# A change to a kernel

A Trainium2 kernel in raw Bass. Each change is traced through the code before it is run; then its result is given, and at the end why.

## The inputs

From the reference program:

~~~python
D_MODEL = 1024
BATCH = 1
SEQ = 512
DEPTH = 1
DEC_BATCH = 8
DEC_SEQ = 4
PAST_LEN = 256
PAGE_SIZE = 128
N_META = 16
EPS = 1e-6
D_FF = 2816
NH_M = 4
DH_M = D_MODEL // NH_M
D_M = NH_M * DH_M
CONV_W = 4
CHUNK_M = 64
NH_D = 8
DH_D = D_MODEL // (2 * NH_D)
DK_D = 2 * DH_D
DV_D = 2 * DH_D
D_D = NH_D * DV_D
ROT_DIM = DH_D // 4
ROPE_THETA = 500000.0
Q_BLOCK = 128
IN_WIDTHS = (D_M, D_M, NH_M, NH_M, NH_D * DK_D, NH_D * DK_D, D_D, D_MODEL, D_MODEL)
N_IN = sum(IN_WIDTHS)
kernel_name = "mlstm_diffattn_gated_hybrid_step"
~~~

The reference program's inputs, by name, type and shape:

~~~text
x_prompt: float32 [1, 512, 1024]
x_sample: float32 [8, 4, 1024]
cache_k: float32 [1, 20, 128, 8, 128]
cache_v: float32 [1, 20, 128, 8, 128]
page_table: int32 [8, 2]
state_C: float32 [1, 8, 4, 256, 256]
state_n: float32 [1, 8, 4, 256]
state_m: float32 [1, 8, 4]
state_conv: float32 [1, 8, 3, 1024]
meta_tokens: float32 [16, 1024]
ffn1_norm: float32 [1, 1024]
ffn1_w_gate: float32 [1, 1024, 2816]
ffn1_w_up: float32 [1, 1024, 2816]
ffn1_w_down: float32 [1, 2816, 1024]
mix_norm: float32 [1, 1024]
w_in: float32 [1, 1024, 7176]
conv_w: float32 [1, 4, 1024]
conv_b: float32 [1, 1024]
w_mq: float32 [1, 4, 256, 256]
w_mk: float32 [1, 4, 256, 256]
w_mv: float32 [1, 4, 256, 256]
b_igate: float32 [1, 4]
b_fgate: float32 [1, 4]
mlstm_norm: float32 [1, 4, 256]
lambda_q1: float32 [1, 64]
lambda_k1: float32 [1, 64]
lambda_q2: float32 [1, 64]
lambda_k2: float32 [1, 64]
subln: float32 [1, 128]
w_proj_a: float32 [1, 1024, 1024]
w_proj_b: float32 [1, 1024, 1024]
w_out: float32 [1, 1024, 1024]
ffn2_norm: float32 [1, 1024]
ffn2_w_gate: float32 [1, 1024, 2816]
ffn2_w_up: float32 [1, 1024, 2816]
ffn2_w_down: float32 [1, 2816, 1024]
final_norm: float32 [1024]
~~~

## The kernel

This version passes the check below. Parts that the changes do not touch are left out, as marked.

~~~python
from collections import namedtuple
from contextlib import ExitStack
import numpy as np
import concourse.bass as bass
from concourse import mybir
D = 1024
SEQ, NMETA, NB, DSEQ = 512, 16, 8, 4
PAST, PAGE = 256, 128
DFF = 2816
HM, DHM = 4, 256
HD, DHD = 8, 64
ROT, THETA = 16, 500000.0
EPS = 1e-6
LAMBDA_INIT = 0.2
NP_ = SEQ + NMETA
NS = NB * DSEQ
T = NP_ + NS
H2 = T // 2
DT = D // 128
# ... lines 20 to 22 left out
OFF_XM, OFF_OM, OFF_GATE = 0, D, 2 * D
OFF_QKV = 2 * D + 2 * HM
# ... lines 25 to 27 left out
BLOCKS = [(0, 128), (128, 128), (256, 128), (384, 128), (512, 16), (NP_, NS)]
# ... lines 29 to 61 left out
    half = ROT // 2
# ... lines 63 to 94 left out
def build(nc, ins, outs, const_ap):
# ... lines 96 to 100 left out
     k_sample, v_sample, C_sample, n_sample, m_sample, conv_sample) = outs
    ctx = ExitStack()
    with ctx:
        cursor = [16512]
        def at(name, shape, dt, offset=None):
            size = int(np.prod(shape[1:])) * 4
            if offset is None:
                offset = cursor[0]
                cursor[0] += (size + 31) // 32 * 32
            return nc.alloc_sbuf_tensor_at(name, shape, dt, offset=offset)
        X = at("X", [128, DT, T], f32)
        xn0 = cursor[0]
        xn_hi = at("xn_hi", [128, DT, T], f32r)
        xn_lo = at("xn_lo", [128, DT, T], f32r)
# ... lines 115 to 128 left out
        R = cursor[0]
# ... lines 130 to 144 left out
        TB4 = DT * T * 4
        RQ = R + EXT * DT * 4 + TB4
# ... lines 147 to 150 left out
        RV = RQ + 2 * TB4
        vtok = at("vtok", [128, 6, D], f32, RV)
        RW = RV + 6 * D * 4
# ... lines 154 to 159 left out
        rn = at("rn", [128, T], f32, RW + 5 * T * 4 + 1792 + 64)
# ... lines 161 to 200 left out
        qkv = at("qkv", [128, 3 * DT, T], f32, R)
# ... lines 202 to 209 left out
        assert 1280 + 256 <= (KD - DT) * 512
        Qh = at("Qh", [128, NB, HD, 8], f32, R - 256 - 3 * T * 4 + 4 * (PAST + NS) * 4)
        Qall = Qh.rearrange("p b h k -> p (b h k)")
        assert 4 * (PAST + NS) * 4 + NB * HD * 8 * 4 <= 3 * T * 4
        own_k = small2[:, 0:HD * NS].rearrange("p (h s) -> p h s", h=HD)
        osb = at("osb", [128, D], f32, R + 3 * TB4 - D * 4)
        pages = [at(f"pages{i}", [128, 2, D], f32, slots + 8 * D * i) for i in range(3)]
        pages += [at(f"pages{i + 3}", [128, 2, D], f32, R + TB4 + TB4 // 2 * i) for i in range(2)]
        PB = len(pages)
# ... lines 219 to 226 stand in the diff
        Psm = at("Psm", [128, 2, 2, PAST + NS], f32, RW + 1024)
        SM_END = 1024 + 4 * (PAST + NS) * 4
        KT4 = 4 * (PAST + NS) * 4
        KT = [[at(f"KT{b}{i}", [128, 4, PAST + NS], f32, o) for i, o in enumerate(where)] for b, where in
              enumerate(((slots + 24576, slots + 24576 + KT4), (R - 256 - 3 * T * 4, RW + SM_END)))]
        assert slots + 24576 + 2 * KT4 <= slots_end and KT4 <= 3 * T * 4 and SM_END + KT4 <= 5 * T * 4
        o_hi = at("o_hi", [128, DT, T], f32r, R + TB4)
        o_lo = at("o_lo", [128, DT, T], f32r, R + 2 * TB4)
        m_hi = at("m_hi", [128, DT, T], f32r, RQ + TB4)
        m_lo = at("m_lo", [128, DT, T], f32r, RV)
        assert RW + 5 * T * 4 + 1792 + 64 + T * 4 <= REND
        assert R + 2 * FT * T * 4 <= REND
# ... lines 239 to 266 left out
        ps = ctx.enter_context(nc.psum_tensor("ps", [128, 8, 512], f32))
# ... lines 268 to 301 left out
        ring_full, ring_act, ring_dve = sem("ring_full"), sem("ring_act"), sem("ring_dve")
        evac = [sem(f"evac{s}") for s in range(2)]
# ... lines 304 to 313 left out
        def feed_forward(tag, c0):
            wg, wu, wd = (ins[f"ffn{tag}_{x}"][0] for x in ("w_gate", "w_up", "w_down"))
# ... lines 316 to 319 left out
        up1, down1 = feed_forward(1, 0)
        up2, down2 = feed_forward(2, NMETA)
        p_xm = two_tiles("xm", DT // 2, win, OFF_XM)
        p_om = two_tiles("om", DT // 2, win, OFF_OM, NMETA)
        p_q = two_tiles("q", DT // 2, win, OFF_QKV, NMETA)
        p_k = two_tiles("k", DT // 2, win, OFF_QKV + D)
        p_v = two_tiles("v", DT // 2, win, OFF_QKV + 2 * D)
# ... lines 327 to 333 stand in the diff
            n = 0 if p in (up1, up2) else p.n
            p.before, panels = panels, panels + n
            p.ev0, evs = evs, evs + (n // 2 if p in (down1, down2) else n)
            p.lo0, los = los, los + {up1: 1, up2: 1, p_om: 2, p_b: 2}.get(p, 0) * p.n
            p.hi0, his = his, his + (p.n if p in (up1, up2, p_b) else 0)
            p.g0, gates = gates, gates + (p.n if p in (p_a, p_b) else 0)
            p.next = order[i + 1] if i + 1 < len(order) else None
        def late(p):
            return p in (p_om, p_b, up2)
        def load(sp, p, j, s):
            col = j * p.width + p.col[s]
            if not isinstance(j, int):
                col = sp.snap(col)
            sp.wait_ge(lo_done[s], j + p.before)
            sp.dma_start(raw[s][:, 0:p.nk, :], panel(p.w[s], p.row[s], p.nk, col)).then_inc(loaded[s], 16)
        def split_hi(act, p, j, s):
            act.wait_ge(loaded[s], (j + p.before) * 16)
            act.wait_ge(mm_done[s], j + p.before)
            act.activation(w_hi[s][:, 0:p.nk, :], raw[s][:, 0:p.nk, :], ACT.Copy).then_inc(hi_done[s], 1)
# ... lines 353 to 356 left out
        def first_product(pe, p, r, s, ks):
            pe.wait_ge(evac[s], p.ev0)
# ... lines 359 to 368 left out
        def product(pe, p, j, s, bank, x_hi, x_lo, k0=0, first=True, last=True, tiles=None, tile_at=None, rest=None, at=None):
            pe.wait_ge(lo_done[s], j + (p.before + 1))
            for half in range(2):
                cols = slice(p.c0 + half * p.half, p.c0 + (half + 1) * p.half)
                for k in range(p.nk):
                    if tiles is not None and half == 0:
                        pe.wait_ge(tiles, k + 1 if tile_at is None else tile_at(k0 + k))
                    if rest is not None and half == 1 and k == 0:
                        pe.wait_ge(tiles, rest)
                    for a, (w, x) in enumerate(((w_hi, x_hi), (w_hi, x_lo), (w_lo, x_hi))):
                        i = at(k0 + k) if at is not None and x is h_hi else k0 + k
                        mm = pe.matmul(ps[:, bank + half, 0:p.half], w[s][:, k, :], x[:, i, cols],
                                       start=first and k == 0 and a == 0,
                                       stop=last and k == p.nk - 1 and a == 2)
            mm.then_inc(mm_done[s], 1)
        def two(bank, p=up1):
            return ps[:, bank:bank + 2, 0:p.half]
        def tok(t, p=up1):
            return t[:, p.c0:].rearrange("p (b n) -> p b n", b=2)
        def dyn(t, j, p=up1):
            return t[:, bass.ds(j, 1), p.c0:].rearrange("p o (b n) -> p (o b) n", b=2)
        def loop(eng, p, body, step=1, first=0):
            n = p.n // step
            with eng.Fori(first, n - 1) as j:
                body(j, p, j + 1)
            body(n - 1, *((p.next, 0) if p.next is not None and not late(p.next) else (None, 0)))
        STAGES = ["load", "project", "states", "heads", "om", "a_qkv", "sample"]
        def begin(eng, name):
            for s in (pe_stage, act_stage, dve_stage):
                eng.wait_ge(s, STAGES.index(name))
        def end(eng, s):
# ... lines 400 to 405 stand in the diff
                   + [("q", 0), ("q", 1)] + [("kt", i) for i in range(4)] + [("q", 2), ("q", 3)]
                   + [("kt", 4), ("kt", 5)] + [("q", i) for i in range(4, DT)])
# ... lines 408 to 414 stand in the diff
            first_job[key] = len(jobs)
            jobs += who
        def ring_bank(n):
            return 2 * (n % 4)
# ... lines 419 to 430 left out
        def ring_done(eng, n):
            eng.wait_ge(ring_act if jobs[n] == "a" else ring_dve, jobs[:n + 1].count(jobs[n]))
# ... lines 433 to 435 left out
        def ring_wait(eng, n):
            eng.wait_ge(ring_full, n + 1)
# ... lines 438 to 442 left out
        def wide(bank, rows_, cols):
            return ps[0:rows_, bank:bank + 2, :].rearrange("p b n -> p (b n)")[:, 0:cols]
# ... lines 445 to 453 left out
        st_k = sem("st_k")
# ... lines 455 to 484 left out
        in_rot, rot_zero = [sem(f"in_rot{i}") for i in range(3)], Again(ones_ready, 1)
        rot_ready, q4_ready, s_full, max_ready, e_ready = (sem("rot_ready"), sem("q4_ready"), sem("s_full"),
# ... lines 487 to 490 left out
        own_ready = Again(lam_row, 1)
# ... lines 492 to 531 left out
        t2 = [tA, tB]
        FILLS = ("nT", "nf", "nn0", "nn1")
        C_PARTS = ((0,), (1,), (2,), (3, 4))
        HBLOCKS = BLOCKS[0:4] + [(512, TAIL)]
# ... lines 536 to 549 left out
        def v_at(g):
            return [(h, g - step(h, 0)) for h in range(1, HD) if -1 <= g - step(h, 0) <= 2]
# ... lines 552 to 564 left out
        def _(sp):
# ... lines 566 to 636 left out
            for s in range(2):
                sp.wait_ge(lo_done[s], p_xm.before + p_xm.n)
            sp.dma_start(mlw[:, 0, :, :], ins["w_mv"][0].rearrange("h (k p) n -> p (h k) n", p=128)).then_inc(in_mv, 16)
            for s in range(2):
                sp.wait_ge(mm_done[s], p_xm.before + p_xm.n)
# ... lines 642 to 650 left out
            sp.wait_ge(ring_full, pj("v", 5) + 1)
# ... lines 652 to 656 left out
            sp.wait_ge(ring_full, pj("k", DT - 1) + 1)
            for n in range(4, 8):
                load_state(n)
            sp.wait_ge(ring_full, pj("q", DT - 1) + 1)
# ... lines 661 to 703 left out
            for s in range(2):
                load(sp, p_om, 0, s)
            load_max(2)
            load_m(1)
            load_max(3)
            load_m(2)
            load_m(3)
            stream(p_om, 1)
# ... lines 712 to 742 stand in the diff
                more(sp, vtok_ready, h0 + n_)
                for i, (t0, n) in enumerate(BLOCKS):
                    dst = v_prompt[0, 0, t0:t0 + n] if i < 5 else v_sample[0].rearrange("b t h d -> (b t) h d")
                    sp.dma_start(dst[:, h0:h0 + n_, :].rearrange("t h d -> t (h d)"),
                                 vtok[0:n, i, 128 * h0:128 * (h0 + n_)]).then_inc(stored, 16)
            def page(b, g):
                return bass.ds(sp.value_load(page_sb[0:1, 2 * b + g:2 * b + g + 1], min_val=0, max_val=N_POOL - 1), 1)
            for h in range(4, HD - 1):
                load(sp, p_v, h // 2, h % 2)
            for i, (is_v, b) in enumerate(PAGES):
                if i == 1:
                    store_v(0)
                    load(sp, p_v, HD // 2 - 1, 1)
                    for s in range(2):
                        sp.wait_ge(lo_done[s], p_v.before + p_v.n)
                if i == 2:
                    sp.wait_ge(mm_done[0], p_v.before + p_v.n)
                if i == 3:
                    store_v(1)
                    sp.wait_ge(mm_done[1], p_v.before + p_v.n)
                if i == 4:
                    store_v(2)
                if i == 14:
                    for s in range(2):
                        sp.dma_start(b_raw[s][:, :, :], panel(p_b.w[s], 0, DT, p_b.col[s])).then_inc(loaded[s], 16)
# ... lines 768 to 794 left out
        def _(pe):
            def transpose(out, in_, k):
                return pe.transpose(out, in_, con[0:k, C_ID:C_ID + k])
            def transpose8(n, in_of, nt, k=128):
                for i in range(DT):
                    mm = transpose(ps[0:nt, ring_bank(n) + i // 4, 128 * (i % 4):128 * (i % 4) + 128], in_of(i), k)
                mm.then_inc(ring_full, 1)
# ... lines 802 to 807 left out
            def first(p, r):
# ... lines 809 to 811 left out
            def up(p):
                def body(j, _q, _jn):
                    pe.wait_ge(evac[0], j + p.ev0)
                    product(pe, p, j, 0, 0, xn_hi, xn_lo)
                    pe.wait_ge(evac[1], j + p.ev0)
                    product(pe, p, j, 1, 2, xn_hi, xn_lo)
                loop(pe, p, body, first=1)
            def down_tile(p, u, j, e, tiles=None, at=None):
                at_ = None if tiles is None else lambda k: u.lo0 + k + 1
                pe.wait_ge(evac[e], j + p.ev0)
# ... lines 822 to 853 left out
            def end_12(p, turn):
                k = DT // 2 - 1
                token(turn, "l3", k)
                seventh(p, a11, 0, 0, (k,), first=True).then_inc(product7, 1)
                seventh(p, a12, 2, 2, (k,), first=True).then_inc(product7, 1)
# ... lines 859 to 886 left out
            def strassen(p, turn):
# ... lines 888 to 898 left out
                else:
                    after(pe, lo7, SPLIT7, turn, "g", F)
                    after(pe, norm7, NORM7, turn, "n", 0)
                    seventh(p, a11, 0, 0, first=True).then_inc(product7, 1)
                    after(pe, hidden7, HIDDEN7, turn, "h", 0)
                    seventh(p, a12, 2, 2, first=True).then_inc(product7, 1)
# ... lines 905 to 913 left out
                for j in range(F + 1, FT):
# ... lines 915 to 920 left out
                    seventh(p, a11, 0, c, first=True).then_inc(product7, 1)
# ... lines 922 to 925 left out
                    seventh(p, a12, 2, c + 2, first=True).then_inc(product7, 1)
# ... lines 927 to 1000 left out
            def pair(p, xs_, first=0, bank=0):
                def body(j, _q, _jn):
                    for s in range(2):
                        pe.wait_ge(evac[s], j + p.ev0)
                        product(pe, p, j, s, bank + 2 * s, *xs_[s])
                loop(pe, p, body, first=first)
            xn = (xn_hi, xn_lo)
# ... lines 1008 to 1099 left out
            def gate_cols():
# ... lines 1101 to 1116 left out
                mm.then_inc(ring_full, 1)
            def query_key(kind, i):
# ... lines 1119 to 1125 left out
                mm.then_inc(ring_full, 1)
            def key_rows(blk):
# ... lines 1128 to 1136 left out
                mm.then_inc(ring_full, 1)
# ... lines 1138 to 1250 left out
            def scores(h):
                def score(out, blk, q0, nq):
                    t0, nt = HBLOCKS[blk]
# ... lines 1254 to 1308 left out
            pe.wait_ge(evac[0], p_om.ev0)
            product(pe, p_om, 0, 0, 0, xn_hi, xn_lo)
            pe.wait_ge(hm_ready, 2 * HM)
            pe.wait_ge(evac[1], p_om.ev0)
            product(pe, p_om, 0, 1, 2, xn_hi, xn_lo)
# ... lines 1314 to 1316 left out
            pair(p_om, (xn, xn), first=1)
            end(pe, pe_stage)
            pe.wait_ge(evac[0], p_a.ev0)
            product(pe, p_a, 0, 0, 0, xn_hi, xn_lo)
# ... lines 1321 to 1328 stand in the diff
                    if h >= 1:
                        more(pe, vtok_ready, h)
                cols = slice(half * H2, half * H2 + H2)
                for k in range(k0, k1):
                    for a, (w, x) in enumerate(((w_hi, xn_hi), (w_hi, xn_lo), (w_lo, xn_hi))):
                        mm = pe.matmul(ps[:, 6 + half, 0:H2], w[h % 2][:, k, :], x[:, k, cols],
                                       start=k == 0 and a == 0, stop=k == DT - 1 and a == 2)
                if half == 1 and k1 == DT:
# ... lines 1337 to 1363 stand in the diff
                        v_rows(h)
# ... lines 1365 to 1379 stand in the diff
                        for j in range(4):
                            mm = pe.matmul(ps[32 * j:32 * j + 32, b + half, 0:264], q4[:, h + j, :],
# ... lines 1382 to 1387 stand in the diff
                    pe.matmul(ps[:, b + m, 0:nk], qkv[64 * m:64 * m + 64, h, q0:nk],
                              qkv[64 * m:64 * m + 64, DT + h, 0:nk], start=True, stop=True)
                for m in range(2):
                    mm = pe.matmul(ps[:, b + m, q0:nk], ident_m[:, :], neg_m[:, :], start=False, stop=True,
                                   skip_group_check=True)
                mm.then_inc(s_full, 1)
            def transposed(g):
                h, i = ITEMS[g]
# ... lines 1396 to 1403 stand in the diff
                        nk = BLOCKS[j][1]
                        mm = pe.matmul(ps[0:nk, 4, 64 * j:64 * j + 64], p[:, 128 * j:128 * j + nk],
                                       con[:, C_QT:C_QT + 64], start=True, stop=True)
                else:
# ... lines 1408 to 1500 left out
            def head_sum(h):
                pe.wait_ge(osq_ready, h + 1)
                if h >= 2:
                    pe.wait_ge(ring_dve, jobs.count("d") + (h if h > 2 else 1))
# ... lines 1505 to 1508 left out
                mm.then_inc(ring_full, 1)
# ... lines 1510 to 1516 left out
            for b in range(NB):
# ... lines 1518 to 1529 left out
                if b >= 1:
                    if b in (1, 3):
                        pe.wait_ge(ring_dve, jobs.count("d") + (2 if b == 1 else HD))
# ... lines 1533 to 1535 left out
            pe.wait_ge(evac[0], p_b.ev0)
            pe.wait_ge(lo_done[0], p_b.before + 1)
# ... lines 1538 to 1546 left out
            pe.matmul(ps[:, 4, 0:HD * NS], ones[:, :], ofac[:, :, NP_:T], start=True, stop=True).then_inc(ring_full, 1)
            gate_part(1, range(2, DT)).then_inc(mm_done[0], 1)
            pe.wait_ge(evac[1], p_b.ev0)
            product(pe, p_b, 0, 1, 2, o_hi, o_lo, tiles=olo_done, rest=HD + 1)
            pair(p_b, (xn, (o_hi, o_lo)), first=1)
            pe.wait_ge(evac[0], p_wo.ev0)
            pe.wait_ge(evac[1], p_wo.ev0)
            pe.wait_ge(lo_done[0], p_wo.before + 1)
            for ks in (range(DT - 1), range(DT - 1, DT)):
                for half in range(2):
                    cols = slice(p_wo.c0 + half * p_wo.half, p_wo.c0 + (half + 1) * p_wo.half)
                    for k in ks:
                        pe.wait_ge(tile_lo, p_b.lo0 + 2 * k + 2)
# ... lines 1560 to 1569 left out
        def _(act):
            def copy(out, in_, scale=1.0):
                return act.activation(out, in_, ACT.Copy, scale=scale)
# ... lines 1573 to 1579 left out
            def tile(r, i, c0=0):
                copy(xn_hi[:, i, c0:], X[:, i, c0:], scale=gcol[:, GAIN[r] + i:GAIN[r] + i + 1]).then_inc(xhi_ready, 1)
# ... lines 1582 to 1585 left out
            def rms(r, p, banks=None):
# ... lines 1587 to 1596 left out
                act.activation(rn[:, p.c0:], rn[:, p.c0:], ACT.Exp, scale=-0.5).then_inc(rn_ready, 1)
# ... lines 1598 to 1758 left out
            def plain(p):
                def body(j, q, jn):
                    prepare(q, jn, 0)
                    prepare(q, jn, 1)
                loop(act, p, body)
# ... lines 1764 to 1796 left out
            def rows_copy():
                act.wait_ge(nm_full, 1)
                copy(rn[:, 0:448].rearrange("p (b n) -> p b n", b=2), ps[:, 0:2, BC:BC + 224])
                copy(rn[:, 448:T], ps[:, 2, BC:BC + 112]).then_inc(rn_ready, 1)
            g_split(0, 0)
            act.wait_ge(ring_dve, 1)
# ... lines 1803 to 1870 left out
            def value_out(blk):
                b = ring_wait(act, pj("v", blk))
                nt = (128, 128, 128, 128, TAIL, 128)[blk]
                copy(vtok[0:nt, blk, :], wide(b, nt, D)).then_inc(ring_act, 1)
            def query_key_out(kind, i):
                b = ring_wait(act, pj(kind, i))
                copy(tok((qm if kind == "q" else km)[:, i, :]), two(b), 1.0 if kind == "q" else DHM ** -0.5).then_inc(ring_act, 1)
# ... lines 1878 to 1885 left out
            copy(cvo[:, :], wide(b, 27, D)).then_inc(ring_act, 1)
# ... lines 1887 to 1953 left out
            def om_body(j, q, jn):
                for s in range(2):
                    prepare(q, jn, s)
                    act.wait_ge(om_in, j * 2 + (s + 1))
                    act.activation(t2[s][:, NMETA:], t2[s][:, NMETA:], ACT.Sigmoid).then_inc(evac[s], 1)
                    act.wait_ge(om_prod, j * 2 + (s + 1))
                    copy(dyn(hm_hi, j * 2 + s, p_om), tok(t2[s], p_om)).then_inc(ohi_ready, 1)
            for j in range(p_om.n):
                om_body(j, *((p_om, j + 1) if j + 1 < p_om.n else (p_om.next, 0)))
                if j == 1:
                    factors(HM - 1, HM)
            end(act, act_stage)
# ... lines 1966 to 1973 stand in the diff
            def v_copy(h):
                more(act, vt_full, h + 1)
                if h == 0:
                    act.wait_ge(st_k, 16 * len(BLOCKS))
                cols = slice(128 * h, 128 * h + 128)
                copy(vtok[:, 0:4, cols], ps[:, 6, :].rearrange("p (b n) -> p b n", b=4))
                copy(vtok[0:32, 4:6, cols], ps[0:32, 7, 0:256].rearrange("p (b n) -> p b n", b=2)).then_inc(vtok_ready.sem, 1)
            for g in range(G + 5):
                if g >= 5:
# ... lines 1983 to 1991 stand in the diff
                    h, i = ITEMS[g]
                    act.wait_ge(max_ready, g + 1)
                    if g >= 4:
# ... lines 1995 to 2001 left out
                    else:
                        nk = 128 * i + 128
                        for m in range(2):
# ... lines 2005 to 2015 stand in the diff
            begin(act, "sample")
            def rows_out(r):
                act.wait_ge(sv_full, 4 * r + 4)
                if r:
                    act.wait_ge(ob_full, r)
                copy(osb[:, :], wide(6, 128, D)).then_inc(osb_ready, 1)
            def head_square(h):
                act.activation(ofac[:, h, NMETA:NP_], qkv[:, h, NMETA:NP_], ACT.Square).then_inc(osq_ready, 1)
            def head_rstd(h):
                act.wait_ge(ring_act, jobs.count("a") + 1)
                act.activation(ofac[:, h, NMETA:NP_], ofac[:, h, NMETA:NP_], ACT.Exp, scale=-0.5).then_inc(ofac_ready, 1)
            def head_hi(h):
                act.wait_ge(on_ready, h + 1)
                copy(o_hi[:, h, NMETA:NP_], qkv[:, h, NMETA:NP_]).then_inc(xhi_ready, 1)
            def first_hi(s):
                act.wait_ge(loaded[s], (p_b.before) * 16)
# ... lines 2032 to 2034 left out
            for b in range(NB):
# ... lines 2036 to 2057 left out
                if b == 3:
                    act.wait_ge(ring_dve, jobs.count("d") + HD)
                    act.activation(ofac[:, :, NMETA:NP_], ofac[:, :, NMETA:NP_], ACT.Ln, bias=con[:, C_EPS:C_EPS + 1],
                                   scale=1.0 / 128).then_inc(ring_act, 1)
# ... lines 2062 to 2069 left out
            act.activation(ofac[:, :, NP_:T], qkv[:, 0:HD, NP_:T], ACT.Square).then_inc(osq_ready, 1)
            act.wait_ge(ring_full, len(jobs) + HD + 1)
            act.activation(ofac[:, :, NP_:T], ps[:, 4, 0:HD * NS].rearrange("p (h s) -> p h s", h=HD), ACT.Ln,
                           bias=con[:, C_EPS:C_EPS + 1], scale=1.0 / 128).then_inc(ring_act, 1)
            head_hi(4)
            head_hi(5)
            act.wait_ge(ring_act, jobs.count("a") + 2)
# ... lines 2077 to 2080 left out
            copy(o_hi[:, :, NP_:T], qkv[:, 0:HD, NP_:T]).then_inc(xhi_ready, 1)
            gated(p_b, ACT.Sigmoid, m_hi)
            for j in range(DT // 2):
                for s in range(2):
# ... lines 2085 to 2089 left out
                    act.wait_ge(evac[s], j + p_wo.ev0 + 1)
# ... lines 2091 to 2143 left out
        def _(v):
# ... lines 2145 to 2158 left out
            def squares(r, i, c0=0):
                v.wait_ge(sq_ready, DT * (r - 1) + i + 1)
                if i:
                    if i >= 2:
                        v.wait_ge(acc_done, (DT - 1) * (r - 1) + i - 1)
                    v.tensor_tensor(acc[:, c0:], acc[:, c0:], sq[:, c0:], ALU.add).then_inc(acc_done, 1)
# ... lines 2165 to 2216 left out
            def sums_31(turn, j):
# ... lines 2218 to 2222 left out
                v.tensor_tensor(S31[:, 1], rawu[j % 2][:, :, 0, :], rawu[j % 2][:, :, 1, :], ALU.add).then_inc(sum7, 1)
            def sum_2(turn, j):
                after(v, sum7, SUM7, turn, "s31", j)
                v.tensor_tensor(S2[:, :, :], S31[:, 1], rawg[:, :, 0, :], ALU.add).then_inc(sum7, 1)
# ... lines 2227 to 2340 left out
            def down(p, r, each):
                def add(j, e):
# ... lines 2343 to 2433 left out
            for j in range(p_xm.n):
                for s in range(2):
# ... lines 2436 to 2443 left out
                    v.wait_ge(evac[s], j + p_xm.ev0 + 1)
# ... lines 2445 to 2461 left out
            v.tensor_tensor(tok(r[4]), ps[0:4, 4:6, 0:H2], tok(rn[0:4, :]), ALU.mult).then_inc(gates_read, 1)
            v.tensor_tensor(tok(r[0]), ps[32:36, 4:6, 0:H2], tok(rn[32:36, :]), ALU.mult).then_inc(gates_read, 1)
# ... lines 2464 to 2506 left out
            v.tensor_copy(small2[:, 80:208], ps[:, bank + 1, 0:128]).then_inc(ring_dve, 1)
            ring_done(v, pj("g", 0))
            for blk, (t0, nt) in enumerate(BLOCKS):
# ... lines 2510 to 2513 left out
                v.tensor_tensor(ktok[0:nt, blk, :].rearrange("p (h d) -> p h d", h=HM),
                                wide(bank, nt, D).rearrange("p (h d) -> p h d", h=HM),
                                acol[0:nt, blk, 1, :].unsqueeze(2).to_broadcast([nt, HM, DHM]),
                                ALU.mult).then_inc(ring_dve, 1)
# ... lines 2518 to 2537 left out
            for n in range(8):
                if n >= 1:
                    pick_q(n - 1)
                for m in range(4 * n, 4 * n + 4):
# ... lines 2542 to 2544 left out
                    v.scalar_tensor_tensor(st, st, wbc[:, h, DSEQ * b + DSEQ - 1:DSEQ * b + DSEQ], ps[:, 2 + m % 4, :],
                                           ALU.mult, ALU.add).then_inc(c_new, 1)
# ... lines 2547 to 2562 left out
                if n in (2, 3):
                    v.wait_ge(fill_full, n + 1)
                    c = ns_[:, 512 * (n - 2):512 * (n - 2) + 512]
                    v.tensor_tensor(c, c, ps[0:NB, 7, :], ALU.add).then_inc(fill_done, 1)
# ... lines 2567 to 2580 left out
            def weighted(h, n):
                blk = max(n - 1, 0)
                t0, nt = HBLOCKS[blk]
# ... lines 2584 to 2587 left out
            def add_inter(h):
                v.wait_ge(hm_ready, 2 * h + 2)
                q = qm[:, 2 * h:2 * h + 2, NP_:T]
                v.tensor_tensor(q, q, inter[:, 2 * h:2 * h + 2, :], ALU.add).then_inc(inter_in, 1)
# ... lines 2592 to 2594 left out
            def mean_square(h, bank):
                v.wait_ge(ssh_full, h + 1)
                v.scalar_tensor_tensor(tok(fac4[:, h, :]), two(bank), 1.0 / DHM, tok(rstd[:, :]),
                                       ALU.mult, ALU.add).then_inc(u_ready, 1)
# ... lines 2599 to 2623 left out
            def om_body(j, q, jn):
                for s in range(2):
                    v.wait_ge(mm_done[s], j + (p_om.before + 1))
                    v.wait_ge(ohi_ready, j * 2 + s)
                    o = tok(t2[s], p_om)
                    v.tensor_tensor(o, two(2 * s, p_om), tok(rn, p_om), ALU.mult).then_inc(om_in, 1)
                    prepare(q, jn, s)
                    v.wait_ge(evac[s], j + (p_om.ev0 + 1))
# ... lines 2632 to 2634 left out
                    v.tensor_tensor(o, o, dyn(fac4, j, p_om), ALU.mult).then_inc(om_prod, 1)
# ... lines 2636 to 2644 left out
            def a_body(j, q, jn):
                v.wait_ge(mm_done[0], j + (p_a.before + 1))
                v.wait_ge(evac[1], j + p_a.ev0)
                v.tensor_tensor(tok(tA, p_a), two(0, p_a), tok(rn, p_a), ALU.mult).then_inc(g_in, 1)
                prepare(q, jn, 0)
                v.wait_ge(evac[0], j + (p_a.ev0 + 1))
                v.wait_ge(mm_done[1], j + (p_a.before + 1))
                v.tensor_tensor(dyn(M, j, p_a), two(2, p_a), tok(tA, p_a), ALU.mult).then_inc(evac[1], 1)
                prepare(q, jn, 1)
            loop(v, p_a, a_body)
            v.wait_ge(mm_done[1], p_a.before + p_a.n)
            v.memset(qkv[:, 0:DT, 0:NMETA], 0.0)
# ... lines 2657 to 2690 stand in the diff
                    more(v, vt_full, h - 1)
                v.tensor_tensor(tok(t2[h % 2]), two(6), tok(rn), ALU.mult).then_inc(evac[h % 2], 1)
            v_out(0)
            def combine(g):
# ... lines 2695 to 2706 left out
                v.scalar_tensor_tensor(p[:, 0, 0:nk], p[:, 0, 0:nk], rinv[:, c:c + 1], p[:, 1, 0:nk],
                                       ALU.mult, ALU.add).then_inc(a_ready, 1)
            for g, (h, i) in enumerate(ITEMS):
                for h_, n in v_at(g):
# ... lines 2711 to 2718 left out
                else:
                    link(v.tensor_tensor(ps[:, b + 1, 248:264], ps[:, b + 1, 248:264], con[:, C_Q:C_Q + 16], ALU.add))
                    v.tensor_reduce(rowmax[:, c:c + 1], ps[:, b:b + 2, 0:264], AX.XY, ALU.max,
                                    negate=True).then_inc(max_ready, 1)
# ... lines 2723 to 2739 stand in the diff
            end(v, dve_stage)
            begin(v, "sample")
            v.memset(AT3[:, :, :, :], 0.0)
            for b in range(2):
                for i in range(2):
                    c = v.tensor_copy(KT[b][i][:, :, PAST:PAST + NS], own_k[:, 4 * i:4 * i + 4, :])
            v.drain().then_inc(qh_ready, 1)
            def back_out(r):
                v.wait_ge(ob_full, r + 1)
                for h in range(HD):
                    c0 = 128 * (h % 2) + 32 * (h // 2) + 4 * h
                    src = wide(6, 128, D).rearrange("p (b k) -> p b k", b=4)[:, :, c0:c0 + 4]
                    c = v.tensor_copy(qkv[:, h, NP_ + 16 * r:NP_ + 16 * r + 16].rearrange("p (b t) -> p b t", t=DSEQ), src)
# ... lines 2753 to 2760 left out
            def head_raw(h):
                v.wait_ge(ring_full, len(jobs) + h + 1)
                v.tensor_copy(ofac[:, h, NMETA:NP_], ps[:, OSUM[h], :]).then_inc(ring_dve, 1)
# ... lines 2764 to 2771 left out
            def first_lo(s):
                v.wait_ge(hi_done[s], p_b.before)
# ... lines 2774 to 2820 left out
            for q in range(2):
                v.wait_ge(lo_done[q], p_b.before + 1)
# ... lines 2823 to 2832 left out
            def b_body(j, q, jn):
                v.wait_ge(mm_done[0], j + (p_b.before + 1))
                v.tensor_tensor(tok(tA, p_b), two(0, p_b), tok(rn, p_b), ALU.mult).then_inc(g_in, 1)
                prepare(q, jn, 0)
                v.wait_ge(evac[0], j + (p_b.ev0 + 1))
                v.wait_ge(mm_done[1], j + (p_b.before + 1))
                v.wait_ge(tile_lo, j * 2 + p_b.lo0)
                v.tensor_tensor(tok(tB, p_b), two(2, p_b), tok(tA, p_b), ALU.mult).then_inc(tile_lo, 1)
                v.wait_ge(tile_lo, j * 2 + (p_b.lo0 + 1))
                v.tensor_tensor(tok(tB, p_b), tok(tB, p_b), dyn(M, j, p_b), ALU.add).then_inc(evac[1], 1)
                prepare(q, jn, 1)
                v.wait_ge(tile_hi, j + (p_b.hi0 + 1))
# ... lines 2845 to 2847 left out
            for j in range(DT // 2):
                for s in range(2):
                    v.wait_ge(mm_done[s], j + p_wo.before + 1)
                    x = dyn(X, j * 2 + s, p_wo)
                    v.tensor_tensor(x, two(4 + 2 * s, p_wo), x, ALU.add).then_inc(evac[s], 1)
# ... lines 2853 to 2872 left out
            def rows_y(i):
                v.wait_ge(yt_full, i + 1)
                v.tensor_copy(ytok[:, :, 128 * i:128 * i + 128],
                              wide(4 + 2 * (i % 2), 128, 640).rearrange("p (t n) -> p t n", n=128)).then_inc(yt_done, 1)
# ... lines 2877 to 2880 left out
            def last_parts():
                for part, (c0, n, rows_) in enumerate(LAST):
                    o, x = tB[:, c0:c0 + n], X[:, DT - 1, c0:c0 + n]
                    v.wait_ge(mm_done[part], down2.before + DT)
                    v.tensor_tensor(o, ps[:, 2 + part, 0:n], rh[:, c0:c0 + n], ALU.mult).then_inc(evac[1], 1)
                    v.wait_ge(evac[1], down2.ev0 + DT // 2 + part)
                    v.tensor_tensor(x, x, o, ALU.add).then_inc(x_ready, 1)
                    if part == 0:
                        rows_y(DT - 2)
                    t0, nt = rows_[0], len(rows_)
# ... lines 2891 to 2903 left out
                    v.tensor_scalar(ytok[:, t0, :], ytok[:, t0, :], r5[:, t0:t0 + 1], None, ALU.mult).then_inc(y_dve, 1)
# ... lines 2905 to 2907 left out
        def _(pool):
# ... lines 2909 to 2937 left out
~~~

## The check

Each version is built for the chip and then run in the instruction-level simulator with its race detector on. The run must end, and the outputs must be finite and agree with the reference within bounds. A version can fail by a data race, a semaphore race, a deadlock, NaN or inf, wrong values, a read of memory that it has not written, or a refusal by the build. The simulator fills memory that was never written with NaN and refuses most reads of bytes that still belong to an earlier tile.

## Change 1, to the kernel above

~~~diff
--- before.py
+++ after.py
@@ -219,8 +219,7 @@
         assert 8 * D <= TB4 // 2
         b_raw = [at(f"b_raw{s}", [128, DT, 128], f32, R + 2 * TB4 + 4096 * s) for s in range(2)]
         assert 8192 <= 8 * NP_ * 4
-        xrot = at("xrot", [128, 3, T], f32, RV)
-        assert RV + 3 * T * 4 <= RW
+        xrot = at("xrot", [128, 3, T], f32, R + 2 * TB4)
         trig = at("trig", [128, 2, T], f32, RW)
         AT = at("AT", [128, 5, NP_], f32, RW)
         AT3 = at("AT3", [128, 2, 3, NS], f32, RW)
@@ -327,7 +326,7 @@
         p_wo = two_tiles("wo", DT // 2, ins["w_out"][0], 0, NMETA)
         p_a = Phase("pa", DT, DT, (win, ins["w_proj_a"][0]), 128, (OFF_GA, 0), c0=NMETA)
         p_b = Phase("pb", DT, DT, (win, ins["w_proj_b"][0]), 128, (OFF_GB, 0), c0=NMETA)
-        order = [up1, down1, p_xm, p_om, p_a, p_q, p_k, p_v, p_b, p_wo, up2, down2]
+        order = [up1, down1, p_xm, p_om, p_a, p_k, p_q, p_v, p_b, p_wo, up2, down2]
         panels = evs = los = 1
         his = gates = 0
         for i, p in enumerate(order):
@@ -400,6 +399,9 @@
             eng.drain().then_inc(s, 1)
         def kr(i):
             return first_job["rotary"] + i
+        KROWS = {2: (0, 1), 3: (2,), 4: (3,), 5: (4,), 6: (5,)}
+        def rotated(n):
+            return (p_k, n, DT + n) if n < DT else (p_q, n - DT, n - DT)
         def krows_bank(i):
             return 4 + 2 * (i % 2)
         PROJECT = ([("v", i) for i in range(6)] + [("cv", 0), ("g", 0)] + [("k", i) for i in range(DT)]
@@ -408,7 +410,7 @@
         RING = {
             "load": ["d"],
             "project": [{"v": "a", "cv": "a", "g": "d", "k": "a", "kt": "d", "q": "a"}[kind] for kind, _ in PROJECT],
-            "rotary": ["d", "a"] * 3,
+            "rotary": ["a"] * 6,
         }
         jobs, first_job = [], {}
         for key, who in RING.items():
@@ -712,31 +714,35 @@
             stream_short(p_a)
             sp.wait_ge(num_full, HM)
             sp.dma_start(trig[:, :, :], const_ap[:, C_COS:C_ALL].rearrange("p (c t) -> p c t", c=2)).then_inc(in_mv, 16)
-            def exchange(i):
-                first, t = (p_q, i) if i < DT else (p_k, i - DT)
-                sp.wait_ge(evac[t % 2], first.ev0 + t // 2 + 1)
-                if i == 0:
+            def exchange(n):
+                p, t, i = rotated(n)
+                sp.wait_ge(evac[t % 2], p.ev0 + t // 2 + 1)
+                if n == 0:
                     more(sp, rot_zero, 1)
-                if i >= 3:
-                    sp.wait_ge(rot_ready, i - 2)
+                if n >= 3:
+                    sp.wait_ge(rot_ready, n - 2)
                 half = ROT // 2
                 for base in (0, 64):
                     for to, fro in ((base, base + half), (base + half, base)):
-                        sp.dma_start(xrot[to:to + half, i % 3, :], qkv[fro:fro + half, i, :]).then_inc(in_rot[i % 3], 16)
+                        sp.dma_start(xrot[to:to + half, n % 3, :], qkv[fro:fro + half, i, :]).then_inc(in_rot[n % 3], 16)
+            def store_k(i):
+                t0, n = BLOCKS[i]
+                ring_done(sp, kr(i))
+                dst = k_prompt[0, 0, t0:t0 + n] if i < 5 else k_sample[0].rearrange("b t h d -> (b t) h d")
+                sp.dma_start(dst.rearrange("t h d -> t (h d)"), vtok[0:n, i, :]).then_inc(st_k, 16)
             for n in range(2 * DT):
-                t = n % DT
-                load(sp, p_q if n < DT else p_k, t // 2, t % 2)
+                p, t, _ = rotated(n)
+                load(sp, p, t // 2, t % 2)
                 if n >= 2:
                     exchange(n - 2)
+                if n >= DT + 4:
+                    store_k(n - DT - 4)
             for h in range(2):
                 load(sp, p_v, 0, h)
                 exchange(2 * DT - 2 + h)
+                store_k(4 + h)
             for h in range(2, 4):
                 load(sp, p_v, h // 2, h % 2)
-            for i, (t0, n) in enumerate(BLOCKS):
-                ring_done(sp, kr(i))
-                dst = k_prompt[0, 0, t0:t0 + n] if i < 5 else k_sample[0].rearrange("b t h d -> (b t) h d")
-                sp.dma_start(dst.rearrange("t h d -> t (h d)"), vtok[0:n, i, :]).then_inc(st_k, 16)
             sp.wait_ge(in_vecs, 16 * 9)
             def store_v(part):
                 h0, n_ = V_STORES[part]
@@ -1321,8 +1327,22 @@
             pe.wait_ge(evac[1], p_a.ev0)
             product(pe, p_a, 0, 1, 2, hm_hi, hm_lo, tiles=tile_lo, tile_at=lambda k: p_om.lo0 + k + 1)
             pair(p_a, (xn, (hm_hi, hm_lo)), first=1)
-            pair(p_q, (xn, xn))
             pair(p_k, (xn, xn))
+            def k_rows(i):
+                t0, nt = BLOCKS[i]
+                b = krows_bank(i)
+                if i == 0:
+                    pe.wait_ge(rot_ready, DT)
+                if i >= 2:
+                    ring_done(pe, kr(i - 2))
+                for f in range(DT):
+                    mm = transpose(ps[0:nt, b + f // 4, 128 * (f % 4):128 * (f % 4) + 128], qkv[:, DT + f, t0:t0 + nt], 128)
+                mm.then_inc(ring_full, 1)
+            for t in range(DT):
+                pe.wait_ge(evac[t % 2], t // 2 + p_q.ev0)
+                product(pe, p_q, t // 2, t % 2, 2 * (t % 2), xn_hi, xn_lo)
+                for i in KROWS.get(t, ()):
+                    k_rows(i)
             def v_part(h, half, k0, k1):
                 if half == 0 and k0 == 0:
                     pe.wait_ge(lo_done[h % 2], p_v.before + h // 2 + 1)
@@ -1337,27 +1357,12 @@
                     mm.then_inc(mm_done[h % 2], 1)
             def v_rows(h):
                 pe.wait_ge(evac[h % 2], p_v.ev0 + h // 2 + 1)
-                if h == 0:
-                    ring_done(pe, kr(5))
                 for blk, (t0, nt) in enumerate(BLOCKS):
                     c0 = 128 * (blk % 4)
                     mm = transpose(ps[0:nt, 6 + blk // 4, c0:c0 + 128], t2[h % 2][:, t0:t0 + nt], 128)
                 mm.then_inc(vt_full.sem, 1)
-            def k_rows(i):
-                t0, nt = BLOCKS[i]
-                b = krows_bank(i)
-                if i >= 2:
-                    ring_done(pe, kr(i - 2))
-                elif i == 1:
-                    pe.wait_ge(evac[0], p_v.ev0 + 1)
-                for f in range(DT):
-                    mm = transpose(ps[0:nt, b + f // 4, 128 * (f % 4):128 * (f % 4) + 128], qkv[:, DT + f, t0:t0 + nt], 128)
-                mm.then_inc(ring_full, 1)
             def between(g):
-                if g < 3:
-                    k_rows(2 * g)
-                    k_rows(2 * g + 1)
-                if g == 3:
+                if g == 1:
                     v_rows(0)
                 for h, n in v_at(g):
                     if n == 2:
@@ -1365,15 +1370,17 @@
                         continue
                     for half, k0, k1 in V_PARTS[n]:
                         v_part(h, half, k0, k1)
+            ring_done(pe, kr(5))
             v_part(0, 0, 0, DT)
             v_part(0, 1, 0, DT)
-            pe.wait_ge(rot_ready, 2 * DT)
             more(pe, mask_ready, 2)
             def scores(g):
                 h, i = ITEMS[g]
                 b = 2 * (g % 2)
                 if g >= 2:
                     pe.wait_ge(e_ready, g - 1)
+                else:
+                    pe.wait_ge(evac[g], p_v.ev0)
                 if i == 4:
                     pe.wait_ge(q4_ready, 1)
                     for half in range(2):
@@ -1382,6 +1389,8 @@
                                            qkv[:, DT + h + j, 264 * half:264 * half + 264], start=True, stop=True)
                     mm.then_inc(s_full, 1)
                     return
+                if i == 0:
+                    pe.wait_ge(rot_ready, DT + h + 1)
                 q0 = 128 * i
                 nk = q0 + 128
                 for m in range(2):
@@ -1396,8 +1405,6 @@
                 pe.wait_ge(a_ready, g + 1)
                 if g >= 1:
                     pe.wait_ge(at_ready, g)
-                else:
-                    ring_done(pe, kr(4))
                 if i == 4:
                     p = Pat[g % 4].rearrange("p m n -> p (m n)")
                     for j in range(5):
@@ -1966,8 +1973,13 @@
             begin(act, "a_qkv")
             gated(p_a, ACT.Sigmoid, None)
             act.wait_ge(mm_done[1], p_a.before + p_a.n)
-            plain(p_q)
             plain(p_k)
+            for t in range(DT):
+                split_hi(act, *((p_q, t // 2 + 1) if t + 2 < DT else (p_v, 0)), t % 2)
+                for i in KROWS.get(t, ()):
+                    nt = BLOCKS[i][1]
+                    act.wait_ge(ring_full, kr(i) + 1)
+                    copy(vtok[0:nt, i, :], wide(krows_bank(i), nt, D)).then_inc(ring_act, 1)
             copy(ident_m[:, :], ident).then_inc(mask_ready.sem, 1)
             copy(neg_m[:, :], con[:, C_NEG:C_NEG + 128]).then_inc(mask_ready.sem, 1)
             act.activation(small[0:1, 60:61], con[0:1, 0:1], ACT.Exp)
@@ -1983,9 +1995,9 @@
                     o_copy(g - 5)
                 if 3 <= g < G + 3:
                     at_copy(g - 3)
-                if g == 4:
+                if g == 1:
                     v_copy(0)
-                for h, n in v_at(g - 1):
+                for h, n in v_at(g):
                     if n == 2:
                         v_copy(h)
                 if g < G:
@@ -2005,11 +2017,6 @@
                             e = act.activation(Pat[g % 4][:, m, 0:nk], ps[:, b + m, 0:nk], ACT.Exp,
                                                bias=rowmax[:, c + m:c + m + 1], accum_out=rowsum[:, c + m:c + m + 1])
                     e.then_inc(e_ready, 1)
-                if g < 3:
-                    i = 2 * g + 1
-                    nt = BLOCKS[i][1]
-                    act.wait_ge(ring_full, kr(i) + 1)
-                    copy(vtok[0:nt, i, :], wide(krows_bank(i), nt, D)).then_inc(ring_act, 1)
                 for h in split_at(g):
                     split_hi(act, p_v, h // 2, h % 2)
             end(act, act_stage)
@@ -2657,34 +2664,35 @@
             v.memset(xrot[:, :, :], 0.0).then_inc(rot_zero.sem, 1)
             v.wait_ge(in_mv, 32)
             cos, sin = trig[:, 0, :], trig[:, 1, :]
-            def rope(i):
-                v.wait_ge(in_rot[i % 3], 64 * (i // 3 + 1))
-                v.tensor_tensor(t2[i % 2][:, :], xrot[:, i % 3, :], sin, ALU.mult)
+            def rope(n):
+                _, _, i = rotated(n)
+                v.wait_ge(in_rot[n % 3], 64 * (n // 3 + 1))
+                v.tensor_tensor(t2[n % 2][:, :], xrot[:, n % 3, :], sin, ALU.mult)
                 link(v.tensor_tensor(qkv[:, i, :], qkv[:, i, :], cos, ALU.mult))
-                v.tensor_tensor(qkv[:, i, :], qkv[:, i, :], t2[i % 2][:, :], ALU.add).then_inc(rot_ready, 1)
+                v.tensor_tensor(qkv[:, i, :], qkv[:, i, :], t2[n % 2][:, :], ALU.add).then_inc(rot_ready, 1)
             def sample_queries():
                 link(v.memset(Qh[:, :, :, :], 0.0))
                 for m in range(2):
                     q = qkv[64 * m:64 * m + 64, 0:HD, NP_:T].rearrange("p h (b t) -> p b h t", t=DSEQ)
                     v.tensor_copy(Qh[64 * m:64 * m + 64, :, :, 4 * m:4 * m + 4], q)
-                v.tensor_copy(own_k, qkv[:, DT:2 * DT, NP_:T]).then_inc(own_ready.sem, 1)
             for n in range(2 * DT):
-                p, t = (p_q, n) if n < DT else (p_k, n - DT)
+                p, t, i = rotated(n)
                 j, s = t // 2, t % 2
                 v.wait_ge(mm_done[s], j + (p.before + 1))
                 if p is p_q:
-                    v.scalar_tensor_tensor(tok(qkv[:, n, :], p), two(2 * s, p), DHD ** -0.5, tok(rn, p),
+                    v.scalar_tensor_tensor(tok(qkv[:, i, :], p), two(2 * s, p), DHD ** -0.5, tok(rn, p),
                                            ALU.mult, ALU.mult).then_inc(evac[s], 1)
                 else:
-                    v.tensor_tensor(tok(qkv[:, n, :]), two(2 * s), tok(rn), ALU.mult).then_inc(evac[s], 1)
+                    v.tensor_tensor(tok(qkv[:, i, :]), two(2 * s), tok(rn), ALU.mult).then_inc(evac[s], 1)
                 if j + 1 < p.n:
                     split_lo(v, p, j + 1, s)
                 else:
                     split_lo(v, p.next, 0, s)
                 if n >= 1:
                     rope(n - 1)
+            v.wait_ge(rot_ready, DT)
+            v.tensor_copy(own_k, qkv[:, DT:2 * DT, NP_:T]).then_inc(own_ready.sem, 1)
             rope(2 * DT - 1)
-            sample_queries()
             def v_out(h):
                 v.wait_ge(mm_done[h % 2], p_v.before + h // 2 + 1)
                 if h >= 2:
@@ -2723,17 +2731,15 @@
                 if g == 0:
                     v.memset(q4[64:128, :, 0:16], 0.0)
                     v.memset(q4[0:64, :, 16:32], 0.0)
+                    v.wait_ge(rot_ready, 2 * DT)
                     for m in range(2):
                         c_ = v.tensor_copy(q4[64 * m:64 * m + 64, :, 16 * m:16 * m + 16],
                                            qkv[64 * m:64 * m + 64, 0:HD, 512:NP_])
                     c_.then_inc(q4_ready, 1)
                 if g >= 1:
                     combine(g - 1)
-                if g < 3:
-                    i_ = 2 * g
-                    nt = BLOCKS[i_][1]
-                    v.wait_ge(ring_full, kr(i_) + 1)
-                    v.tensor_copy(vtok[0:nt, i_, :], wide(krows_bank(i_), nt, D)).then_inc(ring_dve, 1)
+                if g == 2:
+                    sample_queries()
                 for h_ in split_at(g):
                     split_lo(v, p_v, h_ // 2, h_ % 2)
             combine(G - 1)
~~~

### Trace

1. Hunks in order.
- `xrot` moves from `RV` to `R + 2 * TB4`.
- `order` puts `p_k` before `p_q`.
- `KROWS` and `rotated` are added. The six rotary jobs become `["a"] * 6`, affecting `ring_act` and `ring_dve`.
- SP: exchanges run k first, and `store_k` is spread through the loads (`st_k`).
- PE: `k_rows` moves into the `p_q` loop on banks 4 to 7, `v_rows(0)` moves to `between(1)`, and the waits change.
- ACT: all six row copies, `v_copy(0)` at g 1, and `v_copy(h)` one turn earlier.
- DVE: `rope(n)` uses the new order, `own_k` is copied before the last rope, `sample_queries` runs at g 2, and the row copies go.

2. Panel counts. `before`, `ev0` and `next` are all computed from `order`, so `p_a.next` is `p_k`, `p_k.next` is `p_q`, and `p_q.next` is `p_v`. ACT's `plain(p_k)` ends by splitting `p_q` panel 0. Then t = 0..5 splits `p_q` panels 1, 1, 2, 2, 3, 3, and t = 6, 7 splits `p_v` panel 0. DVE's `split_lo` covers the same set: `p_k` j+1, then `p.next`. SP loads `p_k` 0..7, `p_q` 0..7, then `p_v`. The three streams agree.

3. PE's `p_q` loop: `pe.wait_ge(evac[t % 2], t // 2 + p_q.ev0)` then `product(..., 2 * (t % 2), ...)` is the body of `pair` with integers. Banks are 0,1 for even t and 2,3 for odd t. DVE reads `two(2 * s, p)`, the same banks.

4. Does rope pair the right tiles? n = 0 gives `(p_k, 0, 8)`, n = 7 gives `(p_k, 7, 15)`, n = 8 gives `(p_q, 0, 0)`, n = 15 gives `(p_q, 7, 7)`. Exchange n writes slot n % 3 after `rot_ready >= n - 2`, which is rope n-3, the previous user of that slot. Rope waits `64 * (n // 3 + 1)`, four DMAs of 16 per use. The full multiple is waited for, as the Trainium skill's DMA page requires. The exchange's evac wait, `p.ev0 + t // 2 + 1`, names the tile it reads.

5. Can `store_k` in the SP stream deadlock? At n = 12 SP loads `p_q` t 4, runs exchange(10), and waits for ACT copy 0. That copy follows ACT's t = 2 split of `p_q` j 2, s 0, which is the load just issued. PE's `k_rows(0)` follows product t = 2 and waits `rot_ready >= 8`. Rope(7) is issued by DVE at n = 8, and exchange(7) went out at SP n = 9.
- n = 13: copy 1 needs nothing more.
- n = 14: row block 2 follows t = 3, and ACT's t = 3 split needs load 13.
- n = 15: block 3 follows t = 4, and its split needs load 14.
- h = 0: block 4 needs load 15.
- h = 1: block 5 needs `p_v` (0, 0), loaded at h = 0.

Each wait looks only backward, so there is no cycle.

6. Banks of `k_rows`: blocks 0..5 use 4, 6, 4, 6, 4, 6 (with the next bank). Block i waits `kr(i - 2)`, now always a `ring_act` count. Banks 0 to 3 of `p_q` are apart. The removed wait `evac[0], p_v.ev0 + 1` guarded bank 6 against `v_part(0)`, which now comes later. PE's new `ring_done(pe, kr(5))` stands before `v_part(0, 0, 0, DT)` on bank 6. Since `ring_act` is counted, it also covers block 4 on banks 4,5, replacing the wait removed from `transposed`. The former `ring_done` in `v_rows` is covered too.

7. The removed `rot_ready >= 2 * DT` before `scores`. What guards banks 0 to 3 and q? For g = 0 and 1, `pe.wait_ge(evac[g], p_v.ev0)` means every `p_q` evacuation from that bank pair is done. For q, `i == 0` waits `DT + h + 1`, which is k complete and q tile h rotated. This needs (h, 0) to precede the head's other items. `ITEMS` itself is left out, but `v_at` schedules head h's values around `step(h, 0)`, consistent with that being its first item. Items with i = 4 read `q4`, behind `q4_ready`, which DVE raises after `rot_ready >= 16`. That wait sits after rope(15) on the same queue, so it ends.

8. `xrot` at its new place. It takes 3 * 560 * 4 = 6720 bytes from R + 35840, the third part of `qkv`, whose tiles 16 to 23 no printed line uses. `b_raw` (8192 bytes) starts at the same address and is loaded at page 14; SP has by then waited `lo_done` for the whole of `p_v`, later on DVE than rope(15). So `M`, which must outlive `b_raw`'s load, cannot be within these bytes. The `memset` follows `v.wait_ge(mm_done[1], p_a.before + p_a.n)`, so the operands of `p_a` are dead if they lay there.

9. Could the `Pat` buffers be there? The assertion `8192 <= 8 * NP_ * 4` under `b_raw` suggests a buffer of 8 * NP_ floats; the declaration is left out. If so, ACT's first write of `Pat[0]` waits `max_ready >= 1`, raised by DVE after rope(15). Ordered. Whether `ident_m` or `neg_m` lie in the first 6720 bytes is in left-out lines; ACT writes them without waiting for rope(15), which leaves some residual doubt.

10. `vtok` is now written by ACT during `p_q`, while ropes run. The old overlap with `xrot` at RV is exactly what moved away. ACT has waited for the last `p_a` product. `v_copy(0)` still waits `st_k >= 16 * len(BLOCKS)` = 96, six stores, all issued before SP's later `p_v` loads. Block size 128 and bank pair width 1024 match `wide(..., D)`.

11. `v_copy(0)` at ACT g = 1 against `v_rows(0)` in `between(1)`. `v_rows(0)` needs `v_out(0)`, which DVE issues before its loop. Could `v_part(1, ...)` come earlier on PE and wait for `vtok_ready`? The unchanged `v_at` worked with `v_rows(0)` at g = 3, so its first PE entry is at g 3 or later. No cycle there. For later heads ACT waits in turn g for `between(g)`, before exp(g). `scores(g)` needs only exp(g-2), and combine(g-1) only exp(g-1). PE's loop order around `transposed` is left out; a lag of three turns, consistent with `at_copy(g - 3)`, leaves no cycle.

12. `own_k` is copied after `rot_ready >= 8`, when all k tiles are final. `sample_queries` at g = 2 reads q columns `NP_:T`. ACT's `o_copy(0)` comes at g = 5, after exp(4), hence after `max_ready` 5, later than DVE's g = 2. `Qh` is used in the sample stage, behind `begin` and the drain. Its bytes were already kept free through the same period.

13. Counts after the stage use `jobs.count("a")` and `jobs.count("d")`, so moving three jobs from DVE to ACT shifts both sides together. New ACT copies read PSUM as fp32 and write SBUF, which is legal.

14. Weighing: no printed line shows a fault. The riskiest new access is `xrot` over the third part of `qkv`, closed before by the `mm_done` wait of `p_a` and after by DVE's order up to `max_ready` and `lo_done`. Remaining doubt lies in unseen placements and PE's loop order. The forecast is a pass.

Verdict before the run: it passes the check (chance of passing: 80 in 100).

### Result

The version passed the check.

## Why change 1 passed

A near version failed with a data race:

~~~text
PsumBankConflict: PSUM bank conflict (core 0): PE WRITE(ps) and the earlier DVE READ(ps) both use PSUM bank 2, partitions 0-31, and nothing orders them: the earlier instruction is DVE instruction #857 and engine PE is only synchronized with DVE instructions through #853.
[cut]
~~~

From that version to this one:

~~~diff
--- before.py
+++ after.py
@@ -1380,4 +1380,6 @@
                 if g >= 2:
                     pe.wait_ge(e_ready, g - 1)
+                else:
+                    pe.wait_ge(evac[g], p_v.ev0)
                 if i == 4:
                     pe.wait_ge(q4_ready, 1)
@@ -2730,4 +2732,5 @@
                     v.memset(q4[64:128, :, 0:16], 0.0)
                     v.memset(q4[0:64, :, 16:32], 0.0)
+                    v.wait_ge(rot_ready, 2 * DT)
                     for m in range(2):
                         c_ = v.tensor_copy(q4[64 * m:64 * m + 64, :, 16 * m:16 * m + 16],
~~~

The easiest place to break is the hand-over of PSUM banks 0 to 3 from the `p_q` products to the first scores. The passing kernel had `pe.wait_ge(rot_ready, 2 * DT)` before `scores`, and rope 15 follows every q and k evacuation on DVE. The change removes that wait.

What remains is weaker. `v_part(0, 0, 0, DT)` waits `lo_done[0]`, raised by the split at n = 14, and the new `rot_ready` wait for head 0 asks only for 9. Neither covers the evacuation at n = 15, which reads banks 2 and 3. `scores(1)` writes those banks.

`pe.wait_ge(evac[g], p_v.ev0)` closes this. `p_q` has four panels per slot, so `p_v.ev0` is `p_q.ev0 + 4`, the count after the last read.

The near version lacked it, and PE's write met DVE #857 on bank 2 with PE synchronized only through #853. If #853 is the n = 14 split, rope 13's three instructions put the n = 15 evacuation at #857, so that pair is likely.

The other differing line, `v.wait_ge(rot_ready, 2 * DT)`, orders DVE's `q4` copies after its own rope 15. The message does not show that fault; its removal alone is not run. The rule on bank conflicts comes from the message and the Trainium skill's PSUM page.

On a chip. No chip run of this version is shown, and a pass in the simulator leaves that open.

The trace in hindsight. The forecast was right. Step 7 decided it: it asked what replaces the removed `rot_ready` wait and closed both the banks and `q4` with the two lines that the near version lacks. 

The last step ranked `xrot` as the riskiest access, while the run that failed broke at the bank hand-over. The pass settles, for the simulator, the doubts left in steps 9 and 11. Those steps rested on left-out lines: the places of `Pat`, `ident_m` and `neg_m`, the body of `step`, and PE's loop order. Step 7's reading of `ITEMS` was also inferred.

To carry over. When phases are reordered and one broad wait is dropped, list each PSUM bank and each tile that it covered, and find for each the new wait that reaches the last evacuation, not the one before it.
